# A change to a kernel

A Trainium2 kernel in raw Bass. Each change is traced through the code before it is run; then its result is given, and at the end why.

## The inputs

From the reference program:

~~~python
D_MODEL = 1024
BATCH = 1
SEQ = 512
DEPTH = 4
N_MIXERS = 3
EPS = 1e-6
CHUNK = 128
A_WIDTH = 2 * D_MODEL
A_GROUPS = 8
A_GROUP_DIM = A_WIDTH // A_GROUPS
HEAD_DIM = 128
B_HEADS = D_MODEL // HEAD_DIM
B_PATTERNS = ((128, 1), (512, 4), (2048, 16))
N_B_GROUPS = len(B_PATTERNS)
B_WIDTH = B_HEADS * HEAD_DIM
B_IN_WIDTH = 3 * N_B_GROUPS * B_WIDTH + B_WIDTH
ROPE_DIM = HEAD_DIM // 4
ROPE_THETA = 500000.0
POOL_SIZES = (2, 4, 8, 16)
N_POOL = len(POOL_SIZES)
C_WIDTH = 2 * D_MODEL
C_GROUP = C_WIDTH // N_POOL
N_A = (DEPTH + 2) // 3
N_B = (DEPTH + 1) // 3
N_C = DEPTH // 3
DEPTH_2 = 2
GRID_W = 64
CTX_LEN = 256
N_LAYERS_A = (DEPTH_2 + 2) // N_MIXERS
N_LAYERS_B = (DEPTH_2 + 1) // N_MIXERS
N_LAYERS_C = DEPTH_2 // N_MIXERS
N_MOD = 6
HEAD_DIM_2 = 64
N_HEADS = D_MODEL // (2 * HEAD_DIM_2)
V_HEAD_DIM = 2 * HEAD_DIM_2
Q_BLOCK = 128
ROPE_THETA_2 = 10000.0
D_FF = 4 * D_MODEL
HYENA_EMB_DIM = 33
HYENA_FILTER_ORDER = 64
HYENA_SHORT_WIDTH = 3
CONV_WIDTH = 31
def setup_inputs(seed=0):
    out = dict(first_inputs(seed))
    for name, value in second_inputs(seed + 1).items():
        if name != "x":
            out[name + "_2"] = value
    return out
def setup_inputs(seed=0):
    import zlib
    import numpy as np
    out = dict(_drawn_inputs(seed))
    spreads = {}
    factors = {'b_q_gain': 7.577,
     'b_k_gain': 6.677,
     'norm_mix_pre_2': 3.272,
     'norm_mix_post_2': 4.014,
     'norm_mlp_pre_2': 3.641,
     'norm_mlp_post_2': 4.183,
     'attn_lambda_2': 8.0,
     'attn_subln_2': 7.015,
     'hy_b_in_2': 5.621,
     'hy_b_short_2': 6.767,
     'hy_filt_freq_2': 5.085,
     'hy_b_out_2': 8.0}
    for name, (base, spread) in spreads.items():
        noise = np.random.default_rng([zlib.crc32(name.encode()), seed]).standard_normal(out[name].shape)
        drawn = base * np.exp(spread * noise) if base else spread * noise
        out[name] = jnp.asarray(drawn.astype(out[name].dtype))
    for name, factor in factors.items():
        out[name] = (out[name] * factor).astype(out[name].dtype)
    return out
~~~

## The kernel

This version passes the check below. Parts that the changes do not touch are left out, as marked.

~~~python
from contextlib import ExitStack
import numpy as np
import concourse.bass as bass
from concourse import mybir
F32 = mybir.dt.float32
F32R = mybir.dt.float32r
BF16 = mybir.dt.bfloat16
ALU = mybir.AluOpType
ACT = mybir.ActivationFunctionType
AX = mybir.AxisListType
P = 128
S = 512
D = 1024
KD = D // P
TT = S // P
CTX = 256
CT = CTX // P
NK = S + CTX
# ... lines 19 to 53 left out
        self.n, self.at = 0, {}
    def did(self, *event):
        self.n += self.step
        self.at[event] = self.n
        return self.sem, self.step
    def also(self, *event):
        self.at[event] = self.n
    def of(self, *event):
        return self.sem, (self.counted[event] if self.counted is not None else 1)
# ... lines 63 to 65 left out
    def then_inc(self, *a):
        return self
    def wait_ge(self, *a):
        return self
    def sem_inc(self, *a):
        return self
    def matmul(self, *a, **k):
        return self
# ... lines 74 to 79 left out
    return ap.rearrange("a (r n) -> a r n", r=4)
def by_token(ap):
    return ap.rearrange("a (n r) -> a r n", r=4)
def near_keys(ap, t):
    return ap.rearrange("a (r q n) -> a q r n", r=4, q=4)[:, t:t + 2]
def near(ap, q):
# ... lines 86 to 91 stand in the diff
BESIDE = [(fi, w) for fi in range(2) for w in range(2)]
def panels_of(I):
    src, at = [], {}
    def add(w, k0, n0, *name):
        at[name] = len(src)
        src.append(w.rearrange("(k p) n -> p k n", p=P)[:, k0:k0 + KD, n0:n0 + 256])
# ... lines 98 to 101 left out
        for half in range(2):
# ... lines 103 to 146 left out
def setting(nc, ctx, I):
    E = Env()
    def sb(name, shape, dt=F32, st=ctx):
        return st.enter_context(nc.sbuf_tensor(name, shape, dt))
    def phase(*tensors):
        with ExitStack() as st:
            return [sb(n, s, d, st) for n, s, d in tensors]
    E.x = sb("x", [P, KD, S])
    E.Yh, E.Yl = phase(("Yh", [P, KD, S], F32R), ("Yl", [P, KD, S], F32R))
    _, E.hdX = phase(("overYl7", [P, 2 * KD - 1, S], F32), ("hdX", [64, S], F32))
    E.fY, = phase(("fY", [P, 2 * KD, S], F32))
    E.wtH, _, E.pwH = phase(("wtH", [P, TT, 512], F32), ("overY1", [P, TT, S], F32), ("pwH", [P, 4, S], F32))
    sb("overY", [P, 2 * KD, S])
    E.Wr, = phase(("Wr", [P, SLOTS, 2048], F32))
    E.Wl = sb("Wl", [P, SLOTS, 2048], F32R)
    E.Wh = sb("Wh", [P, SLOTS, 2048], F32R)
    E.ones, E.ident = sb("ones", [P, P]), sb("ident", [P, P])
    E.PK = sb("PK", [P, NCOL])
    E.mod = sb("mod", [P, 112])
    E.GC = sb("GC", [P, 2, 5, KD])
    E.sc2 = sb("sc2", [P, KD, 2])
    E.eps = sb("eps", [P, 2])
    E.acc = sb("acc", [P, S])
    E.rc = sb("rc", [P, 2, TT])
    E.rs = sb("rs", [P, 2, S])
    E.sq = sb("sq", [P, 2, S])
    E.tmp = sb("tmp", [P, 4, S])
    E.ps = [ctx.enter_context(nc.psum_tensor(f"ps{b}", [P, S], F32)) for b in range(4)]
    E.psx = ctx.enter_context(nc.psum_tensor("psx", [P, 4, S], F32))
    E.psf = E.psx[:].rearrange("p b n -> p (b n)")
    E.tmpf = E.tmp[:].rearrange("p b n -> p (b n)")
    E.kspec = nc.dram_tensor("kspec", (2, TT, P, D), F32).ap()
    sb("line", [P, 16])
    with ExitStack() as over:
        E.Ah, E.Al = sb("Ah", [P, KD, S], F32R, over), sb("Al", [P, KD, S], F32R, over)
        E.stage, E.rows = phase(("stage", [P, TT, D], F32), ("rows", [P, 4, P], F32))
        E.vA, E.wsT, E.bA, E.szA, E.modw, E.macc, E.ssA, E.vst = phase(
            ("vA", [P, TT, AW], F32), ("wsT", [P, 8, P], F32), ("bA", [P, 8, P], F32), ("szA", [P, 2, S], F32),
            ("modw", [P, 2, 2, 512], F32), ("macc", [P, 512], F32), ("ssA", [P, 16], F32), ("vst", [P, 2, S], F32))
        E.QB, E.KB, E.VB, E.maskB, E.PB, E.ropeB, E.stB, E.PTB, E.szB = phase(
# ... lines 187 to 189 left out
        E.xcC, E.s0C, E.s1C, E.Ch, E.Cl, E.szC, E.cntC = phase(
            ("xcC", [P, 2, S + 16], F32), ("s0C", [P, S + 16], F32), ("s1C", [P, S + 16], F32),
            ("Ch", [P, 4, S], F32R), ("Cl", [P, 4, S], F32R), ("szC", [P, 4, S], F32), ("cntC", [P, 4, S], F32))
        (E.QD1, E.KD1, E.VD1, E.QD0, E.KD0, E.VD0, E.Uh, E.Ul, E.PD, E.ropeD, E.stD, E.colF) = phase(
            ("QD1", [P, 2, S], F32), ("KD1", [P, 2, NK], F32), ("VD1", [P, TT + CT, 256], F32),
            ("QD0", [P, 2, S], F32), ("KD0", [P, 2, NK], F32), ("VD0", [P, TT + CT, 256], F32),
            ("Uh", [P, KD, CTX], F32R), ("Ul", [P, KD, CTX], F32R), ("PD", [P, 2, NK], F32),
            ("ropeD", [P, 2, S], F32), ("stD", [P, 24], F32), ("colF", [P, 16], F32))
        E.cst, E.xctx, E.csq, E.zF, E.kF, E.aF, E.hdF, E.w1F, E.w2F = phase(
            ("cst", [P, CT, D], F32), ("xctx", [P, KD, CTX], F32), ("csq", [P, 4, CTX], F32), ("zF", [33, S], F32),
            ("kF", [64, S], F32), ("aF", [64, S], F32), ("hdF", [64, 2, S], F32), ("w1F", [33, 64], F32), ("w2F", [64, 2, 64], F32))
        _, E.hsF, E.tabF = phase(("overD1", [P, 8, S], F32), ("hsF", [P, 2, 2, TT, 512], F32), ("tabF", [P, 2, TT, 256], F32))
# ... lines 202 to 208 stand in the diff
        ("tabH", [P, 2, TT, 256], F32), ("kS10", [P, 2, 2, 512], F32), ("overu", [P, TT, 512], F32), ("soH", [P, 512], F32))
    _, E.sumH = phase(("over00", [P, 4 * KD + TT, S], F32), ("sumH", [P, 4, S], F32))
    E.kS0 = E.fY[:].rearrange("p (w h f) n -> p w h f n", w=2, h=2)[:, :, 1, :, :]
    E.p1D = E.rs[:].rearrange("p a n -> p (a n)")[:, 0:NK]
    E.rowA, E.sumA = E.rs[:, 1, 0:63], E.rs[:, 1, P:2 * P]
    E.wsr = E.vst[:].rearrange("p a n -> p (a n)").rearrange("p (g n) -> p g n", g=8)
    E.PT, E.gateB = (E.tmp, E.PTB), (E.sq[:, 0, :], E.szB[:])
    E.QD, E.KD, E.VD = (E.QD0, E.QD1), (E.KD0, E.KD1), (E.VD0, E.VD1)
    E.lamD = E.PD[:, 0, 0:256].rearrange("p (a n) -> p a n", a=4)
    E.panels, E.at = panels_of(I)
    E.I = I
    return E
# ... lines 221 to 226 stand in the diff
    t = (2, 10, 5, 13)[n]
    return E.fY[:, t:t + 3, :]
def back_bank(half, n):
    return n if half else (5, 7, 4, 6)[n]
def filtered(E, half, fi):
# ... lines 232 to 234 left out
def shift(E, l, c, k, ctx=False):
# ... lines 236 to 238 left out
    E.signals = {n: Signal(s, step, counted and counted[n]) for n, (s, step) in sems.items()}
    E.T, E.X, E.HI, E.LO, E.A, E.V, E.G = (E.signals[n] for n in ("tile", "aux", "hi", "lo", "act", "dve", "pool"))
    E.RAW = [E.signals[f"raw{s}"] for s in range(SLOTS)]
    E.MODW = [E.signals["modw0"], E.signals["modw1"]]
    E.STK = [E.signals[f"stk{n}"] for n in range(4)]
# ... lines 244 to 247 left out
def sp_program(E, sp):
    LDX, T = E.signals["ld_x"], E.T
    for b in range(TT):
        sp.dma_start(E.stage[:, b, :], E.I["x"][0, b * P:(b + 1) * P, :]).then_inc(*LDX.did(b))
    for p, src in enumerate(E.panels):
        s = p % SLOTS
        if p >= SLOTS:
            sp.wait_ge(*T.of("used", p - SLOTS))
        sp.dma_start(E.Wr[:, s, :].rearrange("p (k n) -> p k n", k=src.shape[1]), src).then_inc(*E.RAW[s].did(p))
    for q in range(2):
        for t in range(TT):
            sp.wait_ge(*(E.V if q and t % 2 else E.A).of("O", t, q))
            sp.dma_start(E.out[0, t * P:(t + 1) * P, q * 512:(q + 1) * 512], E.leave[:, t, q * 512:(q + 1) * 512]).then_inc(*E.signals["out"].did(q, t))
    sp.wait_ge(*E.signals["out"].of(1, TT - 1))
def pool_program(E, pool):
    A, V, G, HI, LO, X = E.A, E.V, E.G, E.HI, E.LO, E.X
    x, tmp = E.x, E.tmp
# ... lines 265 to 275 left out
    def norm(L, hi, lo, cols=S):
        for k in range(1, KD, 2):
            pool.wait_ge(*A.of("nh", L, k))
            pool.tensor_tensor(lo[:, k, :], tmp[:, k % 4, 0:cols], hi[:, k, :].bitcast(F32), ALU.subtract).then_inc(*G.did("h", L, k))
# ... lines 280 to 289 left out
        for half in range(2):
# ... lines 291 to 312 left out
    def rope(i, t):
        g, qk, f = t // 4, t // 2 % 2, t % 2
        q = (E.KB if qk else E.QB)[0:32, g, f, :]
        spare = E.acc[0:32, :] if t % 2 else tmp[0:32, 3, :]
# ... lines 317 to 320 left out
        pool.tensor_tensor(q, q, spare, ALU.add).then_inc(*G.did("B", "rope", i, t))
# ... lines 322 to 331 left out
    def post(L, half=None):
# ... lines 333 to 344 left out
        pool.tensor_tensor(o[:, 0, :], even, odd, ALU.add).then_inc(*G.did("F", "sum", half, fi, w))
        pool.wait_ge(*G.of("F", "sum", half, fi, w))
        pool.tensor_tensor(even, odd if w else even, even if w else odd, ALU.subtract).then_inc(*G.did("F", "kc", half, fi, w))
    def attention():
# ... lines 349 to 353 left out
        for half in range(2):
            for t in range(TT):
                m1, m2 = E.kcF[:, t % 2, 0, :], E.kcF[:, t % 2, 1, :]
                pool.wait_ge(*V.of("F", "m2", half, t))
                pool.tensor_tensor(E.hsF[:, half, 0, t, :], m1, m2, ALU.add).then_inc(*G.did())
                pool.tensor_tensor(E.hsF[:, half, 1, t, :], m1, m2, ALU.subtract).then_inc(*G.did("F", "hs", half, t))
        out("D", 0)
        post("D", 0)
    def mlp(L, half=None):
# ... lines 363 to 371 left out
    def hyena():
        norm("H", E.Ah, E.Al)
        def mirror(half, fi):
            filt = filtered(E, half, fi)
            sums = tmp if half else E.sumH
# ... lines 377 to 425 left out
def pe_program(E, pe):
    T, X, A, V, G, LO = E.T, E.X, E.A, E.V, E.G, E.LO
    x, tmp, tmpf, sq, rc, rs, ones, ident, psx, psf = E.x, E.tmp, E.tmpf, E.sq, E.rc, E.rs, E.ones, E.ident, E.psx, E.psf
    Ah, Al, Yh, Yl = E.Ah, E.Al, E.Yh, E.Yl
    bank = [E.ps[b][:] for b in range(4)] + [psx[:, b, :] for b in range(4)]
    emptied = {}
    def into(b):
        if b in emptied:
            pe.wait_ge(*emptied[b])
# ... lines 435 to 453 left out
        emptied[b] = emptied_by
# ... lines 455 to 461 left out
        emptied[b] = emptied_by
# ... lines 463 to 513 left out
        emptied[6] = A.of("rsq", L)
# ... lines 515 to 518 left out
        emptied[7] = V.of("nt", L, 7)
# ... lines 520 to 530 left out
        emptied[7] = V.of("nt", L, 7)
    def out(L, half, done=0, beside_tile=None):
# ... lines 533 to 558 left out
        emptied[6] = A.of("rsq", "A0")
# ... lines 560 to 566 left out
        emptied[4] = V.of("PK")
# ... lines 568 to 609 left out
        for half in range(2):
# ... lines 611 to 633 left out
    def mixer_b():
# ... lines 635 to 668 left out
        def scores(i, u):
            hh, r = u // 4, u % 4
            b, c0 = 4 + u % 2, u % 4 * P
            into(b)
            if r == 0:
                pe.wait_ge(*G.of("B", "rope", i, 10 + hh))
            for q in range(4):
                t = max(q - 1, 0)
                pe.matmul(bank[b][32 * q:32 * q + 32, 0:256], QB[:, 0, hh, c0 + 32 * q:c0 + 32 * q + 32], near_keys(KB[:, 0, hh, :], t), start=True, stop=True)
            for g in (1, 2):
                m = pe.matmul(bank[b][:, (g + 1) * P:(g + 2) * P], QB[:, g, hh, c0:c0 + P], KB[:, g, hh, c0:c0 + P], start=True, stop=True)
            m.then_inc(*X.did("B", "s", i, u))
            emptied[b] = V.of("B", "sc", i, u)
        def flip(i, u):
            b = 6 + u % 2
            into(b)
            pe.wait_ge(*V.of("B", "pn", i, u))
            for n in range(4):
                m = pe.transpose(bank[b][:, n * P:(n + 1) * P], PB[:, u % 2, n * P:(n + 1) * P], ident[:])
            m.then_inc(*X.did("B", "flip", i, u))
            emptied[b] = A.of("B", "fe", i, u)
# ... lines 690 to 788 left out
    def context(n):
# ... lines 790 to 792 left out
        if n < 3:
            into(7)
            lhs, rhs = (E.w2F[:, n - 1, :], E.hdF[:, n - 1, :]) if n else (E.w1F[:], E.zF[:])
# ... lines 796 to 829 left out
        emptied[b] = A.of("F", "odd" if e else "even", half, fi, w)
    def post(L, last, half=None):
# ... lines 832 to 841 left out
        emptied[7] = V.of("pt", L, 6)
# ... lines 843 to 854 left out
        emptied[6] = A.of("rsq", {"D": "M0", "M0": "H", "H": "M1"}[L])
# ... lines 856 to 863 left out
    def attention():
        norm_sums("D", "A3")
        hd = E.hdX[:].rearrange("p (i e) -> p e i", e=2)
        def tile(i, s):
            b = d_bank(i, s)
            if s < 2:
                p = begin("D", "q", i)
                tile_f(p, s, Ah, Al, b, ("D", "q", i, s), A.of("D", "q", i, s))
                if s == 1:
                    used(p)
            elif s in (2, 4):
                f = s // 2 - 1
                p = begin("D", "k", i)
                tile_f(p, f, Ah, Al, b, ("D", "kl", i, f), A.of("D", "kl", i, f))
                if f and i:
                    used(p)
            elif s == 3:
                p = begin("D", "k", i)
                into(b)
                for f in range(2):
                    for k in range(KD):
                        if i + f == 0:
                            pe.wait_ge(*h_ready("U")(k))
                        m = mm3(bank[b][:, f * CTX:(f + 1) * CTX], part(E.Wh, p, k, f * P, f * P + P, KD), part(E.Wl, p, k, f * P, f * P + P, KD),
                                E.Uh[:, k, :], E.Ul[:, k, :], k == 0, k == KD - 1)
                m.then_inc(*T.did("D", "kc", i))
                emptied[b] = V.of("D", "kc", i)
                if i == 0:
                    used(p)
            else:
                u = s - 5
                p = begin("D", "v", i)
                pair, hi, lo = (((0, 1), E.Uh, E.Ul), ((0, 1), Ah, Al), ((2, 3), Ah, Al))[u]
                tile_t(p, pair, hi, lo, b, ("D", "v", i, u), V.of("D", "v", i, u))
                if u == 2:
                    used(p)
        def scores(g):
            i, h, j = g // 8, g // TT % 2, g % TT
            for b in (4, 5, 6, 7):
                into(b)
            if g % 8 == 0:
                pe.wait_ge(*V.of("D", "kq", i))
            q, k = E.QD[i % 2], E.KD[i % 2]
            for k0, k1 in ((0, S), (S, NK)):
                for r in range(2):
                    m = pe.matmul(psf[:, 2 * S * r + k0:2 * S * r + k1], q[64 * r:64 * r + 64, h, j * P:(j + 1) * P], k[64 * r:64 * r + 64, h, k0:k1], start=True, stop=True)
                    if k0:
                        m.then_inc(*X.did("D", "s", g))
            emptied[4] = emptied[5] = A.of("D", "exp", g, 0)
            emptied[6] = emptied[7] = A.of("D", "exp", g, 1)
        def flip(g):
            into(0)
            pe.wait_ge(*V.of("D", "cmb", g))
            for t in range(4):
                m = pe.transpose(bank[0][:, t * P:(t + 1) * P], E.PD[:, g % 2, t * P:(t + 1) * P], ident[:])
            m.then_inc(*X.did("D", "f0", g))
            emptied[0] = A.of("D", "e0", g)
            into(1)
            for t in range(2):
                m = pe.transpose(bank[1][:, t * P:(t + 1) * P], E.PD[:, g % 2, (4 + t) * P:(5 + t) * P], ident[:])
            m.then_inc(*X.did("D", "f1", g))
            emptied[1] = V.of("D", "e1", g)
        def values(g):
            i, h, j = g // 8, g // TT % 2, g % TT
            c = 2 * (g % 2)
            if j == 0:
                into(2)
            if g % 8 == 0:
                pe.wait_ge(*V.of("D", "v", i, 2))
            for t in range(6):
                if t == 0:
                    pe.wait_ge(*A.of("D", "e0", g))
                if t == 4:
                    pe.wait_ge(*V.of("D", "e1", g))
                m = pe.matmul(bank[2][:, j * P:(j + 1) * P], E.VD[i % 2][:, t, h * P:(h + 1) * P], tmpf[:, c * S + t * P:c * S + (t + 1) * P],
                              start=(t == 0), stop=(t == 5))
            m.then_inc(*X.did("D", "pv", g))
            emptied[2] = A.of("D", "hc", g // TT)
        def sums(h):
            b = 6 if h == D_HEADS - 1 else 0
            pe.wait_ge(*A.of("D", "hc", h))
            into(b)
            rms_sum(sq[:, 0, :], bank[b], ("D", "rs", h))
            emptied[b] = A.of("D", "rq", h)
        def spread(h):
            b = 6 if h == D_HEADS - 1 else 0
            into(b)
            pe.wait_ge(*V.of("D", "ri", h))
            rms_spread(bank[b], ("D", "sp", h))
            emptied[b] = V.of("D", "yn", h)
        def first_out(p, heads):
            for k in heads:
                pe.wait_ge(*y_ready("D", 0)(k))
                for c in range(2):
                    if k == 0:
                        into(c)
                    m = mm3(bank[c], part(E.Wh, p, k, c * P, c * P + P, KD), part(E.Wl, p, k, c * P, c * P + P, KD), Yh[:, k, :], Yl[:, k, :],
                            k == 0, k == KD - 1)
# ... lines 962 to 998 stand in the diff
                T.also("h_end", "D")
            step(n, FILTER_AT.get(n))
        p = begin("D", "o", 0, 0)
        first_out(p, range(3))
        sums(D_HEADS - 1)
        first_out(p, range(3, 5))
        spread(D_HEADS - 1)
# ... lines 1006 to 1009 left out
    def mlp(L, last, half=None):
# ... lines 1011 to 1121 left out
def act_program(E, act):
    T, X, A, V, G, HI, RAW, MODW, STK = E.T, E.X, E.A, E.V, E.G, E.HI, E.RAW, E.MODW, E.STK
    x, tmp, tmpf, sq, rc, rs, psx, psf, ps, eps, acc = E.x, E.tmp, E.tmpf, E.sq, E.rc, E.rs, E.psx, E.psf, E.ps, E.eps, E.acc
    Yh = E.Yh
    I = E.I
# ... lines 1127 to 1139 left out
    def inverse(o, n_feat, done, event):
        act.wait_ge(*X.of(*done))
        act.activation(rc[:, 0, 0:TT], o[:, 0:TT], ACT.Sqrt, bias=eps[:, 0:1], scale=1.0 / n_feat).then_inc(*A.did(*event))
# ... lines 1143 to 1145 left out
    def norm(L, hi, free, bias=None, summed=True, cols=S, half=None):
# ... lines 1147 to 1223 left out
        norm(L, E.Ah, before, summed=None if before else L)
# ... lines 1225 to 1255 left out
        for half in range(2):
# ... lines 1257 to 1283 left out
    def mixer_b():
# ... lines 1285 to 1287 left out
        scale = 1.0 / float(np.sqrt(P))
# ... lines 1289 to 1377 left out
    def mixer_c():
# ... lines 1379 to 1382 left out
        for g in range(4):
            for n in range(2):
                for c in (2 * n, 2 * n + 1):
# ... lines 1386 to 1388 left out
                    act.activation(E.xcC[:, c % 2, 16:], ps[c][:], ACT.Copy).then_inc(*A.did("C", "xc", g, c))
# ... lines 1390 to 1394 left out
                    act.activation(E.Ch[:, c, :], tmp[:, c, :], ACT.Copy).then_inc(*A.did("C", "ch", g, c))
# ... lines 1396 to 1403 left out
            for c in range(4):
# ... lines 1405 to 1407 left out
                act.activation(Yh[:, (g % 2) * 4 + c, :], tmp[:, c, :], ACT.Copy).then_inc(*A.did("C", "yh", g, c))
# ... lines 1409 to 1412 left out
    def load_context():
        LDF, LDD, colF = E.signals["ld_f"], E.signals["ld_d"], E.colF
# ... lines 1415 to 1420 left out
        act.dma_start(colF[0:64, 0:1], I["hy_filt_b1_2"][0].rearrange("(p a) -> p a", a=1)).then_inc(*LDF.did(3))
        act.dma_start(colF[0:64, 1:2], I["hy_filt_b2_2"][0, 0].rearrange("(p a) -> p a", a=1)).then_inc(*LDF.did(4))
        act.dma_start(colF[0:64, 2:3], I["hy_filt_b2_2"][0, 1].rearrange("(p a) -> p a", a=1)).then_inc(*LDF.did(5))
        act.dma_start(colF[0:64, 3:4], I["hy_filt_freq_2"][0].rearrange("(p a) -> p a", a=1)).then_inc(*LDF.did(6))
        act.dma_start(colF[:, 4:9], I["k_tcol"]).then_inc(*LDF.did(7))
    def post(L, last, half=None):
# ... lines 1427 to 1430 left out
        for i, k in enumerate(POST_ORDER):
# ... lines 1432 to 1434 left out
            act.activation(sq[:, i % 2, :], x[:, k, :], ACT.Square).then_inc(*A.did("psq", L, i))
            if half is not None and i in (1, 4, 6):
                halves(half, i // 3)
    def halves(half, n):
        fi, w = BESIDE[n]
        for e, o in ((0, "even"), (1, "odd")):
            b = ((4, 5), (2, 3))[n % 2][e]
            act.wait_ge(*X.of("F", "k", half, fi, w, e))
            if n + e == 0:
                act.wait_ge(*T.of("M0" if half else "D", "o", 3 if half else 0, 7))
            act.activation(spectrum(E, n)[:, 1 + e, :], psx[:, b - 4, :] if b >= 4 else ps[b][:], ACT.Copy).then_inc(*A.did("F", o, half, fi, w))
    def keep(half, pair):
        for n in (2 * pair, 2 * pair + 1):
            fi, w = BESIDE[n]
            act.wait_ge(*G.of("F", "kc", half, fi, w))
            act.dma_start(E.kspec[w].rearrange("(r f) p n -> f p r n", r=2)[fi, :, :, half * 512:half * 512 + 512],
                          spectrum(E, n)[:, 0:2, :]).then_inc(*STK[half + 2 * pair].did(n))
    def attention():
        PD, stD, p1D = E.PD, E.stD, E.p1D
        gate("A3")
        act.activation(E.hdX[:], E.hdF[:, 0, :], ACT.Copy).then_inc(*A.did("F", "hdx"))
# ... lines 1456 to 1458 left out
        act.activation(stD[:, 18:20], stD[:, 16:18], ACT.Exp).then_inc(*A.did("lam"))
        def tile(i, s):
            b = (ps[0][:], ps[1][:], ps[2][:], ps[3][:], None, None, None, psx[:, 3, :])[d_bank(i, s)]
            if i >= 2 and s == 0:
                act.wait_ge(*X.of("D", "s", 8 * i - 9))
            if s < 2:
                act.wait_ge(*T.of("D", "q", i, s))
                act.activation(E.QD[i % 2][:, s, :], b, ACT.Copy).then_inc(*A.did("D", "q", i, s))
                if s == 1:
                    ahead("D", "q", i)
            elif s in (2, 4):
                f = s // 2 - 1
                act.wait_ge(*T.of("D", "kl", i, f))
                act.activation(E.KD[i % 2][:, f, CTX:], b, ACT.Copy).then_inc(*A.did("D", "kl", i, f))
                if f:
                    ahead("D", "k", i)
            elif s == 7:
                ahead("D", "v", i)
        def exp(g, r):
            o = 8 * (g % 2)
            act.wait_ge(*V.of("D", "nm", g))
# ... lines 1480 to 1488 stand in the diff
            if n >= 2:
                act.wait_ge(*V.of("F", "m2", (n - 2) // TT, (n - 2) % TT))
            if n == 0:
                act.wait_ge(*E.signals["ld_g"].of(1))
            act.activation(E.decF[:, n % 2, :], E.dlF[:, half * 512:half * 512 + 512], ACT.Exp, scale=E.colF[:, 4 + t:5 + t]).then_inc(*A.did("F", "dec", half, t))
        for s in D_FIRST:
# ... lines 1495 to 1510 stand in the diff
            if n == 23:
# ... lines 1512 to 1532 stand in the diff
        post("D", False, 0)
    def mlp(L, l, summed, last, half=None):
        if L == "M0":
            act.wait_ge(*X.of("F", "w", 1, TT - 1, 1))
            act.wait_ge(*V.of("F", "m2", 1, TT - 1))
            act.wait_ge(*G.of("F", "hs", 1, TT - 1))
        norm(L, E.Ah, {"M0": "D", "M1": "H"}[L], lambda k: shift(E, l, 3, k), summed, half=0 if L == "M0" else None)
        ahead(L, "i", 0, 0)
        for iq in range(4):
            for n in range(4):
                for c in (2 * n, 2 * n + 1):
# ... lines 1544 to 1547 left out
                    elif iq:
                        act.wait_ge(*V.of(L, "y", iq - 1, c + 4))
                    elif c == 0:
                        act.wait_ge(*V.of("h", L, 6))
                        act.wait_ge(*G.of("h", L, 7))
                    act.activation(tmp[:, b, :], ps[b][:], ACT.Relu).then_inc(*A.did(L, "relu", iq, c))
# ... lines 1554 to 1558 left out
                    act.activation(Yh[:, c, :], tmp[:, b, :], ACT.Copy).then_inc(*A.did(L, "yh", iq, c))
# ... lines 1560 to 1567 left out
    def hyena():
# ... lines 1569 to 1573 left out
        def odd(half, fi):
# ... lines 1575 to 1578 left out
            act.activation(acc[:], co, ACT.Copy).then_inc(*A.did())
            act.activation(E.soH[:], so, ACT.Copy).then_inc(*A.did("H", "odd", half, fi))
# ... lines 1581 to 1585 left out
        for m, part in H_PARTS:
            for f in range(2):
# ... lines 1588 to 1591 left out
                act.activation((E.x0H[:, n, :], tmp[:, f, :], tmp[:, 2 + f, :])[part], ps[b][:], ACT.Identity,
                               bias=pk(E, "hy_b_short_2", part * KD + n), scale=pk(E, "hy_w_short_2", 3 * KD + part * KD + n)).then_inc(*A.did())
# ... lines 1594 to 1597 left out
                act.activation(E.uH[:, r, 1:S + 1], ps[b][:], ACT.Identity,
                               bias=pk(E, "hy_b_in_2", part * KD + 2 * m + f)).then_inc(*A.did("H", "u", m, part, f))
# ... lines 1600 to 1625 left out
        for half in range(2):
            for n in range(4):
# ... lines 1628 to 1630 left out
                act.activation(Yh[:, k, :].rearrange("p (i e) -> p e i", e=2),
                               (psx[:, b - 4, :] if b >= 4 else ps[b][:]).rearrange("p (e i) -> p e i", e=2), ACT.Copy).then_inc(*A.did("H", "yh", k))
# ... lines 1633 to 1659 left out
def dve_program(E, dve):
    T, X, A, V, G, MODW = E.T, E.X, E.A, E.V, E.G, E.MODW
    x, tmp, sq, rc, rs, psx, psf, ps, eps, acc, mod, GC, yt = (
        E.x, E.tmp, E.sq, E.rc, E.rs, E.psx, E.psf, E.ps, E.eps, E.acc, E.mod, E.GC, E.yt)
    Yh, Yl = E.Yh, E.Yl
# ... lines 1665 to 1671 left out
    def inverse(asked, event):
        dve.wait_ge(*A.of(*asked))
        dve.reciprocal(rc[:, 0, 0:TT], rc[:, 0, 0:TT]).then_inc(*V.did(*event))
# ... lines 1675 to 1678 left out
    def norm(L, gain, hi, lo, summed=True, src=x, cols=S, bias=None):
# ... lines 1680 to 1689 left out
        def low(k):
            dve.wait_ge(*A.of("nh", L, k))
            if bias:
                dve.scalar_tensor_tensor(lo[:, k, :], tmp[:, k % 4, 0:cols], bias(k), hi[:, k, :].bitcast(F32), ALU.add, ALU.subtract).then_inc(*V.did("h", L, k))
            else:
                dve.tensor_tensor(lo[:, k, :], tmp[:, k % 4, 0:cols], hi[:, k, :].bitcast(F32), ALU.subtract).then_inc(*V.did("h", L, k))
# ... lines 1696 to 1704 left out
    def out_x(L, half, final, beside_tile=None):
# ... lines 1706 to 1726 left out
    def out_y(L, half, bias=None, add=None, squares=True):
# ... lines 1728 to 1744 left out
    def low(src, k, hi_done, event):
        dve.wait_ge(*hi_done)
        dve.tensor_tensor(Yl[:, k, :], src, Yh[:, k, :].bitcast(F32), ALU.subtract).then_inc(*V.did(*event))
# ... lines 1748 to 1816 left out
        for half in range(2):
# ... lines 1818 to 1843 left out
    def modulation(L, j, c):
        bc = COL["b_mod_2"] + 48 * j
        by_row = lambda ap: ap.rearrange("p (n r) -> p r n", r=4)
        sums = psx[:, 1, P:2 * P].rearrange("p (r n) -> p r n", r=4)
# ... lines 1848 to 1857 left out
    def mixer_b():
        QB, KB, VB, PB, stB, maskB, ropeB = E.QB, E.KB, E.VB, E.PB, E.stB, E.maskB, E.ropeB
        scale = 1.0 / float(np.sqrt(P))
# ... lines 1861 to 1890 left out
        def scores(i, u):
            dve.wait_ge(*X.of("B", "s", i, u))
            if u >= 2:
                dve.wait_ge(*X.of("B", "flip", i, u - 2))
            elif i:
                dve.wait_ge(*X.of("B", "flip", i - 1, 6 + u))
            pinned()
            dve.tensor_tensor_reduce(PB[:, u % 2, :], psx[:, u % 2, :], maskB[:, u % 4, :], 1.0, 10 * NEG,
                                     ALU.add, ALU.max, stB[:, u, 0:1]).then_inc(*V.did("B", "sc", i, u))
            dve.wait_ge(*V.of("B", "sc", i, u))
            dve.tensor_scalar(stB[:, u, 1:2], stB[:, u, 0:1], -scale, None, ALU.mult).then_inc(*V.did("B", "nm", i, u))
# ... lines 1902 to 1959 left out
    def merged_gains():
# ... lines 1961 to 1964 left out
        for l in range(2):
            for w, name, c in ((0, "norm_mix_pre_2", 1), (1, "norm_mix_post_2", 2), (2, "norm_mlp_pre_2", 4), (3, "norm_mlp_post_2", 5)):
                g = E.PK[:, COL[name] + KD * l:COL[name] + KD * l + KD]
                dve.scalar_tensor_tensor(GC[:, l, w, :], mcol(l, c), 1.0 if w % 2 == 0 else 0.0, g, ALU.add, ALU.mult).then_inc(*V.did())
        g = E.PK[:, COL["norm_mix_pre_2"]:COL["norm_mix_pre_2"] + KD]
        dve.scalar_tensor_tensor(GC[:, 0, 4, :], mcol(0, 1, True), 1.0, g, ALU.add, ALU.mult).then_inc(*V.did())
        dve.tensor_scalar(GC[:, 1, 4, 0:1], pk(E, "attn_subln_2", 0), 1.0 - LAM_INIT, None, ALU.mult).then_inc(*V.did("gains"))
        dve.wait_ge(*V.of("gains"))
    def context(c):
# ... lines 1974 to 1980 left out
        if n < 3:
            a, kF, colF = E.aF[:], E.kF[:], E.colF
            dve.wait_ge(*X.of("F", "l", n))
            if n:
                dve.wait_ge(*A.of("F", "hd", n - 1))
            dve.tensor_scalar(a, psx[0:64, 3, :], colF[0:64, n:n + 1], colF[0:64, 3:4], ALU.add, ALU.mult).then_inc(*V.did("F", "a", n))
            dve.wait_ge(*V.of("F", "a", n))
# ... lines 1988 to 1994 left out
            dve.tensor_scalar(a, a, -PI_IN, PI_IN, ALU.max, ALU.min).then_inc(*V.did("F", "arg", n))
        else:
            root("U", CTX)
    def post(L, which):
# ... lines 1999 to 2001 left out
        def scaled(k):
            if k >= 4 and k % 2:
                dve.wait_ge(*G.of("px", L, k - 4))
            dve.scalar_tensor_tensor(tmp[:, k % 4, :], yt[:, k, :], GC[:, l, which, k:k + 1], psx[:, 3, :], ALU.mult, ALU.mult).then_inc(*V.did("pt", L, k))
        scaled(1)
        for k in range(0, KD, 2):
# ... lines 2008 to 2011 left out
            dve.tensor_tensor(x[:, k, :], x[:, k, :], tmp[:, k % 4, :], ALU.add).then_inc(*V.did("px", L, k))
    def attention():
        PD, stD, p1D, ropeD = E.PD, E.stD, E.p1D, E.ropeD
# ... lines 2015 to 2020 left out
        for n in range(2):
            pinned()
            dve.tensor_tensor_reduce(lamD[:, 2 * n, :], lamD[:, 2 * n, :], lamD[:, 2 * n + 1, :], 1.0, 0.0, ALU.mult, ALU.add,
                                     stD[:, 16 + n:17 + n]).then_inc(*V.did("lam", n))
        dve.wait_ge(*A.of("lam"))
        dve.scalar_tensor_tensor(nlam, stD[:, 19:20], -LAM_INIT, stD[:, 18:19], ALU.add, ALU.subtract).then_inc(*V.did("nlam"))
# ... lines 2027 to 2034 left out
        def tile(i, s):
            b = (ps[0][:], ps[1][:], ps[2][:], ps[3][:], None, None, None, psx[:, 3, :])[d_bank(i, s)]
            if s < 2:
                turned(E.QD[i % 2][:, s, :], A.of("D", "q", i, s))
            elif s in (2, 4):
                f = s // 2 - 1
                turned(E.KD[i % 2][:, f, CTX:], A.of("D", "kl", i, f), *(("D", "kq", i) if f else ()))
            elif s == 3:
                dve.wait_ge(*T.of("D", "kc", i))
                dve.tensor_copy(E.KD[i % 2][:, :, 0:CTX], b.rearrange("p (f n) -> p f n", f=2)).then_inc(*V.did("D", "kc", i))
            else:
                u = s - 5
                dve.wait_ge(*T.of("D", "v", i, u))
                if i >= 2:
                    dve.wait_ge(*X.of("D", "pv", 8 * i - 9))
                dve.tensor_copy(E.VD[i % 2][:, 2 * u:2 * u + 2, :], b.rearrange("p (t n) -> p t n", t=2)).then_inc(*V.did("D", "v", i, u))
        def maxima(g):
            o = 8 * (g % 2)
            dve.wait_ge(*X.of("D", "s", g))
            dve.tensor_reduce(stD[:, o:o + 2], psf.rearrange("p (a n) -> p a n", a=2)[:, :, 0:NK], AX.X, ALU.max).then_inc(*V.did())
            dve.wait_ge(*V.now())
            dve.tensor_scalar(stD[:, o + 2:o + 4], stD[:, o:o + 2], -0.125, None, ALU.mult).then_inc(*V.did("D", "nm", g))
        def weights(g):
            o = 8 * (g % 2)
            dve.wait_ge(*A.of("D", "exp", g, 1))
            dve.reciprocal(stD[:, o + 6:o + 8], stD[:, o + 4:o + 6]).then_inc(*V.did())
            dve.wait_ge(*V.now())
            dve.tensor_tensor(stD[:, o + 7:o + 8], stD[:, o + 7:o + 8], nlam, ALU.mult).then_inc(*V.did("D", "st", g))
# ... lines 2063 to 2120 stand in the diff
        norm(L, lambda k: GC[:, l, 2, k:k + 1], E.Ah, E.Al, bias=lambda k: shift(E, l, 3, k))
        for iq in range(4):
            for c in range(8):
                t = tmp[:, c % 4, :]
                dve.wait_ge(*A.of(L, "relu", iq, c))
                dve.tensor_tensor(t, t, t, ALU.mult).then_inc(*V.did(L, "sqr", iq, c))
                if L == "M0" and iq == 0 and c in (2, 5):
                    dve.wait_ge(*E.STK[2 * (c // 4)].of(1 + 2 * (c // 4)))
                low(t, c, A.of(L, "yh", iq, c), (L, "y", iq, c))
# ... lines 2130 to 2133 left out
    def hyena():
        uH, x0H, wH, pwH = E.uH, E.x0H, E.wH, E.pwH
        gate("M0")
        norm("H", lambda k: GC[:, 1, 0, k:k + 1], E.Ah, E.Al, bias=lambda k: shift(E, 1, 0, k))
        dve.wait_ge(*X.of("F", "k", 1, 1, 1, 1))
# ... lines 2139 to 2156 left out
        def product(half, fi, banks):
# ... lines 2158 to 2160 left out
            sums = tmp if half else E.sumH
# ... lines 2162 to 2167 left out
            dve.tensor_tensor(sums[:, 2, :], se, so, ALU.subtract).then_inc(*V.did())
            dve.tensor_tensor(sums[:, 3, :], ce, co, ALU.subtract).then_inc(*V.did("H", "mirrored", half, fi))
# ... lines 2170 to 2193 left out
        for m, part in H_PARTS:
            for f in range(2):
# ... lines 2196 to 2205 left out
                if part == 2:
                    dve.wait_ge(*V.of("H", "ur", c))
                    dve.tensor_tensor(wH[:, n, :], tmp[:, f, :], t, ALU.mult).then_inc(*V.did("H", "w", n))
# ... lines 2209 to 2217 left out
        def low_of(g):
            t = (low_banks + high_banks)[back_bank(g // 4, g % 4)].rearrange("p (e i) -> p e i", e=2)
            dve.wait_ge(*A.of("H", "yh", g))
            dve.tensor_tensor(Yl[:, g, :].rearrange("p (i e) -> p e i", e=2), t, Yh[:, g, :].bitcast(F32).rearrange("p (i e) -> p e i", e=2),
                              ALU.subtract).then_inc(*V.did("H", "y", 0, g))
        for half in range(2):
# ... lines 2224 to 2259 left out
        E = setting(nc, ctx, I)
        E.out = out
        sems = {n: (ctx.enter_context(nc.semaphore(n)), step) for n, step in SIGNALS}
        E.pins = ctx.enter_context(nc.semaphore("pins"))
# ... lines 2264 to 2344 left out
~~~

## The check

Each version is built for the chip and then run in the instruction-level simulator with its race detector on. The run must end, and the outputs must be finite and agree with the reference within bounds. A version can fail by a data race, a semaphore race, a deadlock, NaN or inf, wrong values, a read of memory that it has not written, or a refusal by the build. The simulator fills memory that was never written with NaN and refuses most reads of bytes that still belong to an earlier tile.

## Change 1, to the kernel above

~~~diff
--- before.py
+++ after.py
@@ -86,6 +86,7 @@
     return ap.rearrange("a (r q n) -> a q r n", r=4, q=4)[:, q]
 D_HEADS = 8
 D_UNITS = D_HEADS * TT
+D_LAST = 24
 FILTER_AT = {25 + 4 * half + t: (half, t) for half in range(2) for t in range(TT)}
 H_PARTS = [(0, 0), (0, 1), (0, 2), (1, 0), (1, 1), (1, 2), (2, 1), (2, 2), (3, 1), (3, 2), (2, 0), (3, 0)]
 POST_ORDER = [1, 0, 3, 2, 5, 4, 7, 6]
@@ -202,7 +203,7 @@
         E.yt, = phase(("yt", [P, KD, S], F32))
         E.x0H, E.wH, _, E.uH = phase(("x0H", [P, KD, S], F32), ("wH", [P, KD, S], F32), ("over1", [P, 2, TT, 512], F32),
                                      ("uH", [P, 2, S + 2], F32))
-    E.dlF, E.woF, E.decF, E.kcF = phase(("dlF", [P, D], F32), ("woF", [64, 2 * D], F32), ("decF", [P, 2, S], F32), ("kcF", [P, 2, 2, 512], F32))
+    E.dlF, E.woF, E.decF, E.kcF, E.p1E = phase(("dlF", [P, D], F32), ("woF", [64, 2 * D], F32), ("decF", [P, 2, S], F32), ("kcF", [P, 2, 2, 512], F32), ("p1E", [P, NK], F32))
     E.leave, = phase(("leave", [P, TT, D], F32))
     E.kS11, _, E.tabI, _, E.tabH, E.kS10, _, E.soH = phase(
         ("kS11", [P, 2, 2, 512], F32), ("overAh", [P, TT, S], F32), ("tabI", [P, 2, 2, 512], F32), ("over0", [P, TT + 2 * KD, S], F32),
@@ -221,6 +222,10 @@
 def v_bank(n, u):
     return 2 * u if n == 0 else 2 * ((n + 1) % 2) + u
 D_FIRST = [0, 1, 2, 4, 3, 5, 6, 7]
+def second(E, g):
+    return E.p1E[:] if g > D_LAST and g % 2 else E.p1D
+def behind(h):
+    return 1 if 4 * h >= D_LAST else 0
 def d_bank(i, s):
     return (0, 1, 3, 2, 7, 3, 7, 3)[s] if i == 0 else 3
 def spectrum(E, n):
@@ -962,37 +967,46 @@
                     if k == KD - 1:
                         m.then_inc(*T.did("D", "o", 0, c))
                         emptied[c] = V.of("D", "o", 0, c)
-        def filt(half, t, r):
+        def filt(half, t):
             c0 = half * 512
-            if half + t + r == 0:
+            if half + t == 0:
                 pe.wait_ge(*E.signals["ld_g"].of(1))
                 pe.wait_ge(*A.of("F", "hdx"))
             lhs = hd[:, t // 2, t % 2 * P:(t % 2 + 1) * P]
             into(3)
-            pe.matmul(bank[3], lhs, E.woF[:, r * D + c0:r * D + c0 + 512], start=True, stop=True).then_inc(*X.did("F", "w", half, t, r))
-            emptied[3] = V.of("F", "m2" if r else "m1", half, t)
+            pe.matmul(bank[3], lhs, E.woF[:, c0:c0 + 512], start=True, stop=True).then_inc(*X.did("F", "w", half, t, 0))
+            emptied[3] = V.of("F", "m1", half, t)
+            into("spare")
+            for r in range(2):
+                m = pe.matmul(psx[:, 1 + 2 * r, 256:512], lhs, E.woF[:, D + c0 + r * 256:D + c0 + (r + 1) * 256], start=True, stop=True)
+            m.then_inc(*X.did("F", "w", half, t, 1))
+            emptied["spare"] = V.of("F", "m2", half, t)
         def step(n, f):
-            if f:
-                filt(*f, 0)
+            late = n >= D_LAST
             if n + 1 < D_UNITS:
                 scores(n + 1)
-            if n < D_UNITS:
+            if not late:
                 flip(n)
-            if 1 <= n <= D_UNITS:
+            elif D_LAST <= n - 1 < D_UNITS:
+                flip(n - 1)
+            if 1 <= n <= D_LAST:
                 values(n - 1)
+            elif D_LAST <= n - 2 < D_UNITS:
+                values(n - 2)
             if f:
-                filt(*f, 1)
-            if n >= 5 and (n - 2) % TT == 3:
-                sums((n - 2) // TT)
-            if n >= 6 and (n - 3) % TT == 3:
-                spread((n - 3) // TT)
+                filt(*f)
+            for h in range(D_HEADS - 1):
+                if n == 4 * h + 5 + behind(h):
+                    sums(h)
+                if n == 4 * h + 6 + behind(h):
+                    spread(h)
         p = begin("D", "q", 0)
         first_f("D", p, (d_bank(0, 0), d_bank(0, 1)), [("D", "q", 0, f) for f in range(2)], [A.of("D", "q", 0, f) for f in range(2)])
         used(p)
         for s in D_FIRST[2:]:
             tile(0, s)
         scores(0)
-        for n in range(D_UNITS + 1):
+        for n in range(D_UNITS + 2):
             if n < 24:
                 tile(n // 8 + 1, n % 8)
             if n == 23:
@@ -1480,9 +1494,11 @@
             if r == 0:
                 if g >= 2:
                     act.wait_ge(*X.of("D", "f1", g - 2))
+            elif g > D_LAST + 1:
+                act.wait_ge(*V.of("D", "cmb", g - 2))
             elif g:
                 act.wait_ge(*V.of("D", "cmb", g - 1))
-            act.activation(p1D if r else PD[:, g % 2, :], psf[:, 2 * S * r:2 * S * r + NK], ACT.Exp, bias=stD[:, o + 2 + r:o + 3 + r], scale=0.125,
+            act.activation(second(E, g) if r else PD[:, g % 2, :], psf[:, 2 * S * r:2 * S * r + NK], ACT.Exp, bias=stD[:, o + 2 + r:o + 3 + r], scale=0.125,
                            accum_out=stD[:, o + 4 + r:o + 5 + r]).then_inc(*A.did("D", "exp", g, r))
         def filt(half, t):
             n = 4 * half + t
@@ -1495,16 +1511,17 @@
             tile(0, s)
         exp(0, 0)
         exp(0, 1)
-        for n in range(D_UNITS + 3):
+        for n in range(D_UNITS + 4):
             if n < 24:
                 tile(n // 8 + 1, n % 8)
             if n in FILTER_AT:
                 filt(*FILTER_AT[n])
-            if n < D_UNITS:
-                act.wait_ge(*X.of("D", "f0", n))
-                if n >= 2:
-                    act.wait_ge(*X.of("D", "pv", n - 2))
-                act.activation(tmp[:, 2 * (n % 2), :], ps[0][:], ACT.Copy).then_inc(*A.did("D", "e0", n))
+            g = n if n < D_LAST else n - 1
+            if n != D_LAST and g < D_UNITS:
+                act.wait_ge(*X.of("D", "f0", g))
+                if g >= 2:
+                    act.wait_ge(*X.of("D", "pv", g - 2))
+                act.activation(tmp[:, 2 * (g % 2), :], ps[0][:], ACT.Copy).then_inc(*A.did("D", "e0", g))
             if n + 1 < D_UNITS:
                 exp(n + 1, 0)
                 exp(n + 1, 1)
@@ -1512,21 +1529,19 @@
                 act.wait_ge(*T.of("h_end", "D"))
                 act.dma_start(E.woF[:], I["hy_filt_w_out_2"][0]).then_inc(*E.signals["ld_g"].did(0))
                 act.dma_start(E.dlF[:], I["k_delta"].partition_broadcast(P)).then_inc(*E.signals["ld_g"].did(1))
-            if 1 <= n <= D_UNITS and (n - 1) % TT == 3:
-                h = (n - 1) // TT
-                act.wait_ge(*X.of("D", "pv", n - 1))
-                if h:
-                    act.wait_ge(*V.of("D", "y", 0, h - 1))
-                act.activation(sq[:, 0, :], ps[2][:], ACT.Square).then_inc(*A.did("D", "hs", h))
-                act.activation(acc[:], ps[2][:], ACT.Copy).then_inc(*A.did("D", "hc", h))
-            if n >= 5 and (n - 2) % TT == 3:
-                h = (n - 2) // TT
-                inverse(psx[:, 2, :] if h == D_HEADS - 1 else ps[0][:], P, ("D", "rs", h), ("D", "rq", h))
-            if n >= 6 and (n - 3) % TT == 3:
-                h = (n - 3) // TT
-                act.wait_ge(*V.of("D", "yn", h))
-                act.activation(Yh[:, h, :], acc[:], ACT.Copy).then_inc(*A.did("D", "yh", h))
-            if n == D_UNITS:
+            for h in range(D_HEADS):
+                if n == 4 * h + 4 + behind(h):
+                    act.wait_ge(*X.of("D", "pv", 4 * h + 3))
+                    if h:
+                        act.wait_ge(*V.of("D", "y", 0, h - 1))
+                    act.activation(sq[:, 0, :], ps[2][:], ACT.Square).then_inc(*A.did("D", "hs", h))
+                    act.activation(acc[:], ps[2][:], ACT.Copy).then_inc(*A.did("D", "hc", h))
+                if n == 4 * h + 5 + behind(h):
+                    inverse(psx[:, 2, :] if h == D_HEADS - 1 else ps[0][:], P, ("D", "rs", h), ("D", "rq", h))
+                if n == 4 * h + 6 + behind(h):
+                    act.wait_ge(*V.of("D", "yn", h))
+                    act.activation(Yh[:, h, :], acc[:], ACT.Copy).then_inc(*A.did("D", "yh", h))
+            if n == D_UNITS + 1:
                 for w in range(2):
                     act.dma_start(E.tabF[:, w, :, :], I["k_tab0"][w].rearrange("(k p) n -> p k n", p=P)).then_inc(*E.signals["ld_t"].did(w))
         out("D", 0, True, E.yt, "D")
@@ -2063,58 +2078,63 @@
         def combine(g):
             o = 8 * (g % 2)
             a = PD[:, g % 2, :]
+            p1 = second(E, g)
             dve.wait_ge(*V.of("D", "st", g))
-            dve.tensor_scalar(p1D, p1D, stD[:, o + 7:o + 8], None, ALU.mult).then_inc(*V.did())
+            dve.tensor_scalar(p1, p1, stD[:, o + 7:o + 8], None, ALU.mult).then_inc(*V.did())
             dve.wait_ge(*V.now())
-            dve.scalar_tensor_tensor(a, a, stD[:, o + 6:o + 7], p1D, ALU.mult, ALU.add).then_inc(*V.did("D", "cmb", g))
-        def filt(half, t, r):
+            dve.scalar_tensor_tensor(a, a, stD[:, o + 6:o + 7], p1, ALU.mult, ALU.add).then_inc(*V.did("D", "cmb", g))
+        def filt(half, t):
             n = 4 * half + t
-            m, dec = E.kcF[:, t % 2, r, :], E.decF[:, n % 2, :]
-            dve.wait_ge(*X.of("F", "w", half, t, r))
-            if r == 0:
-                dve.wait_ge(*A.of("F", "dec", half, t))
-                if n >= 2:
-                    dve.wait_ge(*G.of("F", "hs", (n - 2) // TT, (n - 2) % TT))
-                dve.tensor_tensor(m, ps[3][:], dec, ALU.mult).then_inc(*V.did("F", "m1", half, t))
-            elif t == 0:
-                dve.scalar_tensor_tensor(m, ps[3][:], E.colF[:, 8:9], dec, ALU.mult, ALU.mult).then_inc(*V.did("F", "m2", half, t))
+            m1, m2, dec = E.kcF[:, t % 2, 0, :], E.kcF[:, t % 2, 1, :].rearrange("p (a n) -> p a n", a=2), E.decF[:, n % 2, :]
+            dec2, w2 = dec.rearrange("p (a n) -> p a n", a=2), psf.rearrange("p (a n) -> p a n", a=2)[:, :, NK:2 * S]
+            dve.wait_ge(*X.of("F", "w", half, t, 0))
+            dve.wait_ge(*A.of("F", "dec", half, t))
+            if n >= 2:
+                dve.wait_ge(*G.of("F", "hs", (n - 2) // TT, (n - 2) % TT))
+            dve.tensor_tensor(m1, ps[3][:], dec, ALU.mult).then_inc(*V.did("F", "m1", half, t))
+            dve.wait_ge(*X.of("F", "w", half, t, 1))
+            if t == 0:
+                dve.scalar_tensor_tensor(m2, w2, E.colF[:, 8:9], dec2, ALU.mult, ALU.mult).then_inc(*V.did("F", "m2", half, t))
             else:
-                dve.tensor_tensor(m, ps[3][:], dec, ALU.mult).then_inc(*V.did("F", "m2", half, t))
+                dve.tensor_tensor(m2, w2, dec2, ALU.mult).then_inc(*V.did("F", "m2", half, t))
         for s in D_FIRST:
             tile(0, s)
         maxima(0)
         weights(0)
-        for n in range(D_UNITS + 3):
-            if n < D_UNITS:
+        for n in range(D_UNITS + 4):
+            late = n >= D_LAST
+            if late and n + 1 < D_UNITS:
+                maxima(n + 1)
+            if not late:
                 combine(n)
             copied = n % 8 in (3, 5, 6, 7)
             if n < 24 and copied:
                 tile(n // 8 + 1, n % 8)
-            if n + 1 < D_UNITS:
+            if not late:
                 maxima(n + 1)
-            if n in FILTER_AT:
-                filt(*FILTER_AT[n], 0)
             if n < 24 and not copied:
                 tile(n // 8 + 1, n % 8)
-            if n < D_UNITS:
-                dve.wait_ge(*X.of("D", "f1", n))
-                if n >= 2:
-                    dve.wait_ge(*X.of("D", "pv", n - 2))
-                dve.tensor_copy(tmp[:, 2 * (n % 2) + 1, 0:256], ps[1][:, 0:256]).then_inc(*V.did("D", "e1", n))
+            g = n - 1 if late else n
+            if n != D_LAST and g < D_UNITS:
+                dve.wait_ge(*X.of("D", "f1", g))
+                if g >= 2:
+                    dve.wait_ge(*X.of("D", "pv", g - 2))
+                dve.tensor_copy(tmp[:, 2 * (g % 2) + 1, 0:256], ps[1][:, 0:256]).then_inc(*V.did("D", "e1", g))
+            if late and n < D_UNITS:
+                combine(n)
             if n + 1 < D_UNITS:
                 weights(n + 1)
             if n in FILTER_AT:
-                filt(*FILTER_AT[n], 1)
-            if n >= 5 and (n - 2) % TT == 3:
-                h = (n - 2) // TT
-                inverse(("D", "rq", h), ("D", "ri", h))
-            if n >= 6 and (n - 3) % TT == 3:
-                h = (n - 3) // TT
-                dve.wait_ge(*X.of("D", "sp", h))
-                dve.wait_ge(*A.of("D", "hc", h))
-                dve.scalar_tensor_tensor(acc[:], acc[:], GC[:, 1, 4, 0:1], psx[:, 2, :] if h == D_HEADS - 1 else ps[0][:],
-                                         ALU.mult, ALU.mult).then_inc(*V.did("D", "yn", h))
-                low(acc[:], h, A.of("D", "yh", h), ("D", "y", 0, h))
+                filt(*FILTER_AT[n])
+            for h in range(D_HEADS):
+                if n == 4 * h + 5 + behind(h):
+                    inverse(("D", "rq", h), ("D", "ri", h))
+                if n == 4 * h + 6 + behind(h):
+                    dve.wait_ge(*X.of("D", "sp", h))
+                    dve.wait_ge(*A.of("D", "hc", h))
+                    dve.scalar_tensor_tensor(acc[:], acc[:], GC[:, 1, 4, 0:1], psx[:, 2, :] if h == D_HEADS - 1 else ps[0][:],
+                                             ALU.mult, ALU.mult).then_inc(*V.did("D", "yn", h))
+                    low(acc[:], h, A.of("D", "yh", h), ("D", "y", 0, h))
         out_y("D", 0)
         post("D", 1)
     def mlp(L, l, summed, before):
~~~

### Trace

1. The hunks, in order.
- `D_LAST = 24`: a new constant.
- `p1E` [P, 768] fp32 joins the `dlF/woF/decF/kcF` phase.
- `second(E, g)` gives `p1E` for odd g > 24, else `p1D`; `behind(h)` is 1 for h = 6, 7.
- PE `filt`: both products in one call; the second goes to `psx[:, 1 + 2 * r, 256:512]` (banks 5 and 7) under the key `"spare"`. `step` delays `flip`, `values`, `sums`, `spread` by one from n = 24; the loop gets one more trip.
- ACT `exp`: r = 1 waits on `cmb` g − 2 for g > 25 and writes `second(E, g)`.
- ACT loop: the `e0` copy, the head work and the `tabF` load come one step later.
- DVE `combine` uses `second`; DVE `filt` reads `psf` columns 768:1024 of each half; in late steps `maxima(n + 1)` comes first and `combine(n)` after `e1`.

2. Space. `p1E` starts after 4096 + 8192 + 4096 + 8192 = 24576 bytes and ends at 27648. `Ah` and `Al` together are 32768 bytes, and other phases at that base are larger, so nothing grows. Its first write is `exp(25, 1)` at ACT step 24, after `act.wait_ge(*T.of("h_end", "D"))` at step 23, so the reads of `Al` are finished by then.

3. Coverage on PE. `flip`: n = 0..23 gives units 0..23, n = 24 none, n = 25..32 gives 24..31. `values`: n = 1..24 gives 0..23, n = 25 none (23 < 24), n = 26..33 gives 24..31. `sums(6)` runs at 30 and `spread(6)` at 31. ACT and DVE run n to 35: `hc` 7 at 33, `inverse` 7 at 34, `yn` 7 at 35. Every unit and head appears once.

4. The second-map buffer. Units 24, 26, 28, 30 use `p1D`; 25, 27, 29, 31 use `p1E`. `exp(25, 1)` still waits on `cmb` 24; `exp(26, 1)` waits on `cmb` 24, the last reader of `p1D`; `exp(27, 1)` waits on `cmb` 25. Each buffer is written under its name before `combine` reads it, behind `weights` waiting on `A.of("D", "exp", g, 1)`. These waits close it.

5. Is there a cycle at the switch? ACT step 24: `exp(25, 0)` needs `nm` 25 and `f1` 23; `exp(25, 1)` needs `cmb` 24. DVE step 24: `maxima(25)`, then `combine(24)`, then `weights(25)`. `maxima(25)` needs `scores(25)`, first in PE step 24, which needs `exp(24, 1)` from ACT step 23. No cycle. Step 25: ACT copies `e0` 24 after `f0` 24; PE issues `scores(26)` (needs `exp(25, ·)`, done in step 24), then `flip(24)`. ACT's `exp(26, 0)` needs `f1` 24, issued there. It runs through.

6. The new PSUM operand. `scores` writes `psf[:, 2 * S * r + k0:2 * S * r + k1]`: for (512, 768) that is bank 5 columns 0:256 (r = 0) and bank 7 columns 0:256 (r = 1). `filt` writes columns 256:512 of those same banks, and `w2` = `[:, :, 768:1024]` reads them back. The bytes match between writer and reader, and `woF` columns D + c0 + r·256 match the halves of `m2`. The bytes are disjoint from the scores, the banks are not. The operand is legal: one PSUM tensor input, N = 256, `start=True` clearing only bits.

7. Does anything keep engines apart on banks 5 and 7? The Trainium skill, "PSUM — Partial Sum Buffer", states that two engines on one bank and quadrant at once raise a collision even at disjoint columns, reads against reads included, and that guards must go by bank. All these accesses cover 128 partitions. Take n = 25, `filt(0, 0)`.
- PE order: `scores(26)`, `flip(24)`, `filt(0, 0)`. Waits before the spare matmuls: `cmb` 24, `into(0)`, `into(1)`, `ld_g`, `hdx`, `into(3)`, `into("spare")` (no entry yet). There is no `into(5)` or `into(7)`.
- Readers of `scores(26)`: DVE `maxima(26)` reads `psf ... [:, :, 0:NK]`, banks 4 to 7, first in DVE step 25; ACT `exp(26, 0)` reads banks 4 and 5, `exp(26, 1)` banks 6 and 7, in ACT step 25.
- `cmb` 24 comes from DVE step 24, before `maxima(26)`. `emptied[0]` and `emptied[1]` stem from `e0`/`e1` 23 or `yn`, all earlier. So no PE wait follows `maxima(26)` or `exp(26, r)`.
- The reverse order: `maxima(26)` waits only on `X.of("D", "s", 26)`; `exp(26, 0)` on `nm` 26 and `f1` 24. Both events precede `filt` in PE's program.
The PE writes into banks 5 and 7 are unordered against a VectorE read and two ScalarE reads of the same banks. The timing is close as well: `exp(26, 0)` is released by `f1` 24, and the spare matmuls are issued directly after that flip and one bank 3 matmul.

8. Later trips. n = 26, `filt(0, 1)`: `into("spare")` waits on `m2` (0, 0), the end of DVE step 25, which precedes `maxima(27)`; the gap of step 7 repeats against unit 27. It repeats through n = 30 (unit 31). At n = 31 and 32, `flip(30)` waits on `cmb` 30 and `flip(31)` on `cmb` 31; only the latter follows `exp(31, 1)`, so n = 31 can still overlap ACT.

9. The DVE read of `w2` against the next scores. `m2` (0, 0) is last in DVE step 25. `scores(27)` at PE step 26 does `into(4..7)`, which holds `A.of("D", "exp", 26, r)` only; `emptied["spare"]` is not consulted. So PE writes banks 5 and 7, columns 0:256, with no order to DVE's read of columns 256:512. DVE's `weights(26)` is released by the same `exp(26, 1)`, so both start together: a second unordered pair on the same banks.

10. The `stD` slots after the reorder. `maxima(n + 1)` rewrites `o:o + 4` of unit n − 1; its bias readers `exp(n − 1, r)` precede `weights(n − 1)` in DVE order through the wait on `exp`. `exp(g, 0)` rewrites `PD[:, g % 2]` and `o + 4` after `f1` g − 2, which follows `cmb` g − 2. `weights(n + 1)` writes `o + 6:o + 8` after `combine(n − 1)`, ordered through `exp(n + 1, ·)` and `f1` n − 1. These chains hold.

11. Heads 6 and 7. `sq`/`acc` for head 6 are written at ACT step 29 after `pv` 27 (PE step 29); `values(28)` at step 30 does `into(2)` on `hc` 6. `sums(6)` follows `flip(29)` on bank 0 through `into(0)` on `e0` 29; `flip(30)` waits on `rq` 6, from ACT step 30. `hc` 7 waits on `y` 6 from DVE step 31. No cycle there. The `tabF` load at ACT step 33 follows `pv` 31, as it did at step 32 before.

12. Weighing. Build, coverage, waits for `p1E` and deadlock freedom trace clean, and the bytes computed would be the intended ones. The fault is steps 7 to 9: no semaphore orders the spare writes and the `w2` read against other engines on banks 5 and 7, on any schedule. The first pair met is the PE write of `filt(0, 0)` at n = 25 against `maxima(26)` or `exp(26, 0)`. The forecast is a PSUM bank conflict reported as a data race; a pass would need the check to judge by bytes only.

Verdict before the run: it fails with a data race (chance of passing: 14 in 100).

### Result

The version failed with a data race.

~~~text
PsumBankConflict: PSUM bank conflict (core 0): PE WRITE(psx) and the earlier PE WRITE(psx) both use PSUM bank 7, partitions 0-31, and nothing orders them: the earlier instruction is PE instruction #10429 and engine PE is only synchronized with PE instructions through #10419. PSUM collision: two Tensor Engine matmuls from different row tiles (stationary operands at SBUF partitions 64 and 0, tiling mode 64x128) write the same PSUM bank quadrant (partitions 0-127 and 0-127) without ordering. The PE array runs different row tiles of one tiling mode concurrently; on trn2 this is NRT error 1004 (PSUM_COLLISION) at 4 or more fp32 columns per matmul and silently wrong sums at 1-2 columns.
Prior Instruction I-12354 :  PE Matmult out=[dt.float32@psx_set+1536:[[2048, 128], [1, 256]]] in=[dt.float32@KD1_set+98816:[[1536, 64], [1, 256]], dt.float32@QD1_set+65792:[[1024, 64], [1, 128]]] start_tensor_calc=True stop_tensor_calc=True tile_size=(64, 128) tile_position=(64, 0)  update:S[aux]++1
Current Instruction I-12369 :  PE Matmult out=[dt.float32@psx_set+1792:[[2048, 128], [1, 256]]] in=[dt.float32@woF_set+1280:[[2048, 64], [1, 256]], dt.float32@hdX_set:[[512, 64], [2, 128]]] start_tensor_calc=True stop_tensor_calc=True tile_size=(64, 128) tile_position=(0, 0)  update:S[aux]++1
~~~

## Trying a fix

The message pairs two PE writes of psx bank 7. The prior, I-12354, is the r = 1 matmul of `scores` for columns 512:768, on row tile 64 at byte 1536. The current, I-12369, is the r = 1 spare matmul of `filt`, on row tile 0 at byte 1792. PE is synchronised only through #10419, before #10429. Change 1 put the product there behind `into("spare")`, which guards neither bank 5 nor 7. Steps 7 to 9 found the missing DVE and ACT order on these banks, not this row-tile pair. A repair can order the spare writes after both `exp` reads of the latest scores, and the next `scores` after `m2`. The `emptied` entries 5 and 7 supply both directions, because `exp` follows `maxima`, which follows the score matmuls.

~~~diff
--- before.py
+++ after.py
@@ -977,9 +977,10 @@
             pe.matmul(bank[3], lhs, E.woF[:, c0:c0 + 512], start=True, stop=True).then_inc(*X.did("F", "w", half, t, 0))
             emptied[3] = V.of("F", "m1", half, t)
-            into("spare")
+            into(5)
+            into(7)
             for r in range(2):
                 m = pe.matmul(psx[:, 1 + 2 * r, 256:512], lhs, E.woF[:, D + c0 + r * 256:D + c0 + (r + 1) * 256], start=True, stop=True)
             m.then_inc(*X.did("F", "w", half, t, 1))
-            emptied["spare"] = V.of("F", "m2", half, t)
+            emptied[5] = emptied[7] = V.of("F", "m2", half, t)
         def step(n, f):
             late = n >= D_LAST
~~~

The waits on `exp` order the spare writes after the score writes, `maxima` and both ScalarE reads; the next `scores` then waits on `m2`. A cycle is the new risk. PE step n waits for `exp(n + 1, 1)`, which needs `cmb` n - 1 and `f1` n - 1, both issued earlier. DVE `filt` comes after `weights(n + 1)`, and `m2` needs nothing later from PE. A fault hidden in the delayed steps or in left-out lines remains possible. Chance of passing: 83 in 100.

The patched version passed the check.

The run confirms that ordering banks 5 and 7 in both directions passes; each direction was not tested alone, and the patched version was not run on a chip. The patch cures the fault and keeps the split product in the spare columns. It gives up the overlap of the second product with both `exp` reads of unit n + 1, and of the next `scores` with the `w2` read. By the rule of step 7 both overlaps are bank collisions as well, but the message reported another pair, two PE writes. The offsets 1536 and 1792 in the message count fp32 elements, not bytes as the try has it: with 2048 elements to a partition they are columns 0 and 256 of bank 7. The try's wait of PE step n for `exp(n + 1, 1)` holds for n = 25 to 30; at n = 31 and 32, which issue no new scores, `into(5)` and `into(7)` wait for the previous `m2`.

## Why change 1 failed

The rule, stated by the message and by the Trainium skill, "PSUM — Partial Sum Buffer": matmuls from different row tiles of one tiling mode may not write one bank and quadrant together, and software must order them. Before the change `filt` wrote only `bank[3]`, and `into(3)` ordered each product after the DVE read of the last one.

The skill gives error 1004 from 4 columns, and these matmuls write 256. Whether the eight matmuls and transposes in between keep this pair apart on a chip was not run. The same write is also unordered against `exp(26, 1)` on bank 7, which the skill counts as a collision.

The trace in hindsight. The right instruction was found, against the wrong partner. Step 7 decided it: no `into(7)` before the spare matmuls at n = 25. It tested other engines only and missed the row-tile warning in the page it cited.

- Step 12, "The first pair met is ... against `maxima(26)` or `exp(26, 0)`": the reported partner is PE's own `scores(26)`, r = 1.
- Step 8, "n = 31 can still overlap ACT": `into("spare")` waits on `m2` of DVE step 30, issued after `weights(31)` waited on `exp(31, 1)`.
- Steps 8 and 9, `m2` "is last in DVE step 25": `inverse` for head 5 follows (4·5 + 5 = 25).
- Step 1, "delays `flip`, `values`, `sums`, `spread` by one from n = 24": `values(23)` stays at n = 24, and `sums(5)` and `spread(5)` stay at 25 and 26, since `behind(5)` is 0. Only units from 24 and heads 6 and 7 move.

The result settles step 12's doubt: the check does not judge by bytes only.

To carry over. When a change puts a matmul output into free columns of a PSUM bank already in use, list every user of that bank, PE included, and compare the start partitions of the stationary operands. Where the users share a quadrant of the bank, writers from different row tiles of one tiling mode need a wait, directly or through a chain of waits, or an explicit drain between them, and accesses from different engines need an order made by semaphores, directly or through a chain of waits.
